# A change to a kernel

A Trainium2 kernel in raw Bass. Each change is traced through the code before it is run; then its result is given, and at the end why.

## The inputs

From the reference program:

~~~python
D_MODEL = 1024
BATCH = 1
SEQ = 256
DEPTH = 1
GRID_W = 64
CTX_LEN = 256
HEAD_DIM = 64
D_MIX = D_MODEL
NA_HEADS = (D_MIX // 2) // HEAD_DIM
NA_WIDTH = NA_HEADS * HEAD_DIM
NA_WIN_R = 8
NA_WIN_C = 16
DIFF_QK = HEAD_DIM
DIFF_V = 2 * DIFF_QK
DIFF_HEADS = (D_MIX - NA_WIDTH) // DIFF_V
DIFF_WIDTH = DIFF_HEADS * DIFF_V
DIFF_QK_WIDTH = 2 * DIFF_HEADS * DIFF_QK
QKV_WIDTH = 3 * NA_WIDTH + 2 * DIFF_QK_WIDTH + DIFF_WIDTH
Q_BLOCK = 128
ROPE_THETA = 10000.0
PEER_HEADS = 8
PEER_NKEYS = 128
PEER_EXPERTS = PEER_NKEYS * PEER_NKEYS
PEER_QDIM = 256
PEER_TOPK = 16
TOKEN_BLOCK = 128
N_MOD = 6
EPS = 1e-6
kernel_name = "hybrid_natten_diffattn_peer_block"
_drawn_inputs = setup_inputs
def setup_inputs(seed: int = 0) -> dict:
    key = jax.random.key(seed)
    ks = jax.random.split(key, 16)
    nrm = lambda k, shape, s: s * jax.random.normal(k, shape, jnp.float32)
    return {
        "x": nrm(ks[0], (BATCH, SEQ, D_MODEL), 1.0),
        "c": nrm(ks[1], (BATCH, D_MODEL), 1.0),
        "ctx": nrm(ks[2], (BATCH, CTX_LEN, D_MODEL), 1.0),
        "c_ctx": nrm(ks[3], (D_MODEL,), 1.0),
        "w_ada": nrm(ks[4], (DEPTH, D_MODEL, N_MOD * D_MODEL), 0.5 * D_MODEL ** -0.5),
        "b_ada": nrm(ks[5], (DEPTH, N_MOD * D_MODEL), 0.02),
        "g_norm": 1.0 + nrm(ks[6], (DEPTH, 4, D_MODEL), 0.02),
        "w_in": nrm(ks[7], (DEPTH, D_MODEL, QKV_WIDTH), D_MODEL ** -0.5),
        "na_rel_bias": nrm(ks[8], (DEPTH, NA_HEADS, 2 * NA_WIN_R - 1, 2 * NA_WIN_C - 1), 0.1),
        "diff_lambda": nrm(ks[9], (DEPTH, 4, DIFF_QK), 0.1),
        "diff_subln": 1.0 + nrm(ks[10], (DEPTH, DIFF_V), 0.02),
        "w_out": nrm(ks[11], (DEPTH, D_MIX, D_MODEL), D_MIX ** -0.5),
        "peer_wq": nrm(ks[12], (DEPTH, D_MODEL, PEER_HEADS * PEER_QDIM), D_MODEL ** -0.5),
        "peer_keys": nrm(ks[13], (DEPTH, PEER_HEADS, 2, PEER_NKEYS, PEER_QDIM // 2), (PEER_QDIM // 2) ** -0.5),
        "peer_u": nrm(ks[14], (DEPTH, PEER_EXPERTS, D_MODEL), D_MODEL ** -0.5),
        "peer_v": nrm(ks[15], (DEPTH, PEER_EXPERTS, D_MODEL), D_MODEL ** -0.5),
    }
def setup_inputs(seed=0):
    import zlib
    import numpy as np
    out = dict(_drawn_inputs(seed))
    spreads = {}
    factors = {'na_rel_bias': 3.813, 'diff_lambda': 2.72}
    for name, (base, spread) in spreads.items():
        noise = np.random.default_rng([zlib.crc32(name.encode()), seed]).standard_normal(out[name].shape)
        drawn = base * np.exp(spread * noise) if base else spread * noise
        out[name] = __import__('jax').numpy.asarray(drawn.astype(out[name].dtype))
    for name, factor in factors.items():
        out[name] = (out[name] * factor).astype(out[name].dtype)
    return out
~~~

## The kernel

This version passes the check below. Parts that the changes do not touch are left out, as marked.

~~~python
import concourse.bass as bass
from concourse import mybir
from contextlib import ExitStack, contextmanager
D = 1024
T = 256
CTX = 256
LC = T + CTX
P = 128
NC = D // P
HD = 64
GRID_W = 64
WIN_C = 16
WIN_R = 8
NA_HEADS = 8
DIFF_HEADS = 4
LAMBDA_INIT = 0.2
EPS = 1e-6
SCALE = HD ** -0.5
PH = 8
NK = 128
TOPK = 16
NMOD = 6
MASKED = -1e30
REMOVED = -3.0e38
PW = 1024
HALF = NK // 2
GATES0 = 84
KP0, QP0, VP0, WO0, WQ0, U0, V0 = 0, 8, 16, 24, 32, 48, 176
PIECES = 304
ADA_N = 256
ADA_BLOCKS = NMOD * D // ADA_N
ADA_FIRST = 2 * D // ADA_N
SH1, SC1, GT1, SH2, SC2, GT2 = (k * NC for k in range(NMOD))
C_ID, C_ONE, C_IOTA, C_PERM, C_SEL, C_I16, C_END = 0, 128, 256, 384, 512, 514, 530
S_B, S_G, S_LN, S_END = 0, 48, 80, 81
R_COS, R_SIN, R_MASK, R_LAM, R_END = 0, 256, 512, 768, 1024
class Steps:
    def __init__(self, eng, sem):
        self.eng, self.sem, self.n, self.local = eng, sem, 0, 0
    def add(self, ins):
        ins.then_inc(self.sem, 1)
        self.n = self.n + 1
        self.local += 1
    def wait(self):
        self.eng.wait_ge(self.sem, self.n)
    def link(self, ins):
        self.add(ins)
        self.wait()
    def drained(self):
        self.eng.drain()
@contextmanager
def repeat(eng, times, steps, per_time):
    base, local = steps.n, steps.local
    with eng.Fori(0, times) as i:
        steps.n = base + i * per_time
        yield i
    assert steps.local - local == per_time, (steps.local - local, per_time)
    steps.n = base + times * per_time
def program(nc, xT_d, cT_d, cst_d, small_d, tab_d, ada_d, bias_d, keys_d, stream_d, out_d):
    f32, f32r, u32 = mybir.dt.float32, mybir.dt.float32r, mybir.dt.uint32
    ALU = mybir.AluOpType
    ACT = mybir.ActivationFunctionType
    AX = mybir.AxisListType.X
    ds = bass.ds
    whole = ExitStack()
    with whole:
        def on(stack, name, shape, dt=f32):
            return stack.enter_context(nc.sbuf_tensor(name, shape, dt))
        def sem(name):
            return whole.enter_context(nc.semaphore(name))
        raw = on(whole, "raw", [P, 4, PW])
        hi = on(whole, "hi", [P, 2, PW], f32r)
        lo = on(whole, "lo", [P, 2, PW], f32r)
        x1T = on(whole, "x1T", [P, NC, T])
        cst = on(whole, "cst", [P, C_END])
        small = on(whole, "small", [P, S_END])
        mod = on(whole, "mod", [P, NMOD * NC, 2])
        gs = on(whole, "gs", [P, 2, NC, 2])
        gg = on(whole, "gg", [P, 2, NC])
        fin = on(whole, "fin", [P, 16])
        mhalf = on(whole, "mhalf", [P, 8])
        lng = on(whole, "lng", [P, 1])
        var = on(whole, "var", [P, 16])
        rms = on(whole, "rms", [P, 16])
        w_hi = on(whole, "w_hi", [P, 2, T], f32r)
        w_lo = on(whole, "w_lo", [P, 2, T], f32r)
        place1 = ExitStack()
        tok_hi = on(place1, "tok_hi", [P, NC, T], f32r)
        tok_lo = on(place1, "tok_lo", [P, NC, T], f32r)
        place1.close()
        x1n = on(whole, "x1n", [P, 2, D])
        ggB = on(whole, "ggB", [P, D])
        on(whole, "below_place2", [P, D])
        place2 = ExitStack()
        xT = on(place2, "xT", [P, NC, LC])
        kT = on(place2, "kT", [P, NC, LC])
        qraw = on(place2, "qraw", [P, 4, T])
        dvar = on(place2, "dvar", [P, 8])
        drms = on(place2, "drms", [P, 8])
        qz = on(place2, "qz", [P, 16, T])
        vN = on(place2, "vN", [P, 4, D])
        ada = on(place2, "ada", [P, 4, NC, ADA_N])
        cT = on(place2, "cT", [P, NC, 2])
        cS = on(place2, "cS", [P, NC, 32])
        rows = on(place2, "rows", [P, 2, ADA_N])
        turned = on(place2, "turned", [P, 2, T])
        diag = turned[:, :, :].rearrange("p a (b t) -> p (a b) t", t=P)
        rstd = on(place2, "rstd", [P, LC])
        tab = on(place2, "tab", [P, R_END])
        lamt = on(place2, "lamt", [P, 2, HD])
        lam = on(place2, "lam", [P, 4])
        mraw = on(place2, "mraw", [P, 4])
# ... lines 113 to 136 left out
        TAIL = 96
        late = ExitStack()
        on(late, "below_tail", [P, TAIL * T])
        sc = on(late, "sc", [P, 32, NK])
        sv = on(late, "sv", [P, 32, TOPK])
        si = on(late, "si", [P, 32, TOPK])
        work = on(late, "work", [P, 4, NK])
        m16 = on(late, "m16", [P, 4, TOPK])
        i16 = on(late, "i16", [P, 4, TOPK], u32)
        cand = on(late, "cand", [P, TOPK * TOPK])
        ab = on(late, "ab", [P, 2, TOPK], u32)
        abf = on(late, "abf", [P, 2, TOPK])
        eq = on(late, "eq", [P, 2, TOPK, TOPK])
        best = on(late, "best", [P, 2, PH, TOPK])
        ijs = on(late, "ijs", [P, 2, 2, PH, TOPK])
        gate = on(late, "gate", [P, 2 * PH, TOPK])
        gsum = on(late, "gsum", [P, 2 * PH])
        late.close()
        act_t = on(whole, "act_t", [P, NK, T])
        slot = on(whole, "slot", [P, 3, T])
        ohi = on(whole, "ohi", [P, 16, HALF])
        idx = on(whole, "idx", [P, 16])
        ghj = on(whole, "ghj", [P, 16, NK])
        fout = act_t[:, 0:16, :].rearrange("p (a c) t -> p a (c t)", a=4)
        PB = [whole.enter_context(nc.psum_tensor(f"PB{b}", [P, 512], f32)) for b in range(8)]
        x_loaded, c_loaded, cst_loaded, small_loaded, tab_loaded = map(
            sem, ["x_loaded", "c_loaded", "cst_loaded", "small_loaded", "tab_loaded"])
        bias_loaded, keys_loaded = sem("bias_loaded"), sem("keys_loaded")
        ada_first = [sem(f"ada_first{k}") for k in range(4)]
        ada_loaded = [sem(f"ada_loaded{k}") for k in range(4)]
        raw_loaded = [sem(f"raw_loaded{k}") for k in range(4)]
        hi_ready, lo_ready = sem("hi_ready"), sem("lo_ready")
        hi_used, piece_done = sem("hi_used"), sem("piece_done")
        dve_step, act_step, pool_step = sem("dve_step"), sem("act_step"), sem("pool_step")
        zeroed, silu_done = sem("zeroed"), sem("silu_done")
        xsq_done, xcol_done, xvar_ready, xrms_ready, xdiag_ready, xbc_done, xbc_copied = map(
            sem, ["xsq_done", "xcol_done", "xvar_ready", "xrms_ready", "xdiag_ready", "xbc_done", "xbc_copied"])
        xsum_ready, ysum_ready, x1sum_ready = map(sem, ["xsum_ready", "ysum_ready", "x1sum_ready"])
        ada_used, rows_ready, mod_summed, mod_ready = map(
            sem, ["ada_used", "rows_ready", "mod_summed", "mod_ready"])
        h_ready, h_hi_ready, h_lo_ready = sem("h_ready"), sem("h_hi_ready"), sem("h_lo_ready")
        kq_copied, v_copied = sem("kq_copied"), sem("v_copied")
        swapped, roped = sem("swapped"), sem("roped")
        lam_dot, lam_exp = sem("lam_dot"), sem("lam_exp")
        bias_ready = sem("bias_ready")
        scored, max_ready, exp_done, prob_ready = map(sem, ["scored", "max_ready", "exp_done", "prob_ready"])
        transposed, probT_ready, pv_done, att_copied = map(
            sem, ["transposed", "probT_ready", "pv_done", "att_copied"])
        dsq_done, dcol_done, dvar_ready, drms_ready, ddiag_ready, dbc_done, att_ready = map(
            sem, ["dsq_done", "dcol_done", "dvar_ready", "drms_ready", "ddiag_ready", "dbc_done", "att_ready"])
        tok_hi_ready, tok_lo_ready = sem("tok_hi_ready"), sem("tok_lo_ready")
        ysq_done, yg_ready, ycol_done, yvar_ready, yrms_ready, ydiag_ready, ybc_done, x1_ready = map(
            sem, ["ysq_done", "yg_ready", "ycol_done", "yvar_ready", "yrms_ready", "ydiag_ready", "ybc_done",
                  "x1_ready"])
        x1sq_done, x1col_done, x1var_ready, x1rms_ready, x1diag_ready, x1bc_done, h2_ready = map(
            sem, ["x1sq_done", "x1col_done", "x1var_ready", "x1rms_ready", "x1diag_ready", "x1bc_done",
                  "h2_ready"])
        q_copied, s_done, s_copied = sem("q_copied"), sem("s_done"), sem("s_copied")
        act_done = sem("act_done")
        best_ready, gexp_done, gate_ready, slotT_done, slot_ready = map(
            sem, ["best_ready", "gexp_done", "gate_ready", "slotT_done", "slot_ready"])
        ohi_ready, ghj_ready, gate_done, weighted = map(sem, ["ohi_ready", "ghj_ready", "gate_done", "weighted"])
        final_rows, final_rows_copied = sem("final_rows"), sem("final_rows_copied")
        w_hi_ready, w_lo_ready = sem("w_hi_ready"), sem("w_lo_ready")
        ftile_done, fsq_done, fvar_ready, frms_ready, y_ready, out_ready, out_stored = map(
            sem, ["ftile_done", "fsq_done", "fvar_ready", "frms_ready", "y_ready", "out_ready", "out_stored"])
        ident = cst[:, C_ID:C_ID + P]
        ones = cst[:, C_ONE:C_ONE + P]
        iota = cst[:, C_IOTA:C_IOTA + P]
        perm = cst[:, C_PERM:C_PERM + P]
        sel = cst[:, C_SEL:C_SEL + 2]
        iota16 = cst[:, C_I16:C_I16 + TOPK]
        units = [("d", h, t) for h in range(DIFF_HEADS) for t in range(2)]
        units += [("n", h, t) for h in range(NA_HEADS) for t in range(2)]
        maps_of, k = [], 0
        for kind, _, _ in units:
            n = 2 if kind == "d" else 1
            maps_of.append(list(range(k, k + n)))
            k += n
        N_UNITS = len(units)
        N_AHEADS = DIFF_HEADS + NA_HEADS
        def ada_bank(b):
            return 5 if b < ADA_FIRST and b % 2 else 6
        ATT_ORDER = [4, 5, 6, 7, 0, 1, 2, 3]
        unit_of_map = [u for u, ks in enumerate(maps_of) for _ in ks]
        QUADS = T // 4
        TWELVE_AT = [0, 1, 3, 4, 6, 7, 9, 10, 12]
        EIGHT_AT = [0, 2, 3, 5, 6, 7, 8]
        block = whole.enter_context(nc.Block())
        @block.sync
        def _(sp):
            def load(n, k):
                sp.dma_start(raw[:, k, :], stream_d[ds(n, 1), :, :].rearrange("a p w -> p (a w)")
                             ).then_inc(raw_loaded[k], 16)
            sp.wait_ge(ada_loaded[1], 16)
            for k in range(4):
                load(k, k)
            with sp.Fori(1, PIECES // 4) as i:
                for k in range(4):
                    sp.wait_ge(lo_ready, 4 * i + k - 3)
                    load(4 * i + k, k)
            for k in range(4):
                sp.wait_ge(out_ready, k + 1)
                sp.dma_start(out_d[0, (k // 2) * P:(k // 2 + 1) * P, (k % 2) * 512:(k % 2 + 1) * 512],
                             fout[:, k, 0:512]).then_inc(out_stored, 16)
            sp.wait_ge(out_stored, 64)
        @block.gpsimd
        def _(pool):
            own = Steps(pool, pool_step)
            def load_ada(b, k):
                pool.dma_start(ada[:, k, :, :],
                               ada_d[ds(b, 1), :, :].rearrange("a p (c n) -> p (a c) n", c=NC)
                               ).then_inc(ada_loaded[k], 16)
            def inverse_root(out, of, ready, count, done):
                pool.wait_ge(ready, count)
                nc.gpsimd.tensor_tensor(out, of, mhalf[:, 0:out.shape[1]], ALU.pow).then_inc(done, 1)
            own.link(nc.gpsimd.memset(mhalf[:, :], -0.5))
            for k in range(4):
                pool.wait_ge(ada_used, k + 1)
                load_ada(4 + k, k)
                if k == 1:
                    inverse_root(rms[:, 0:4], var[:, 0:4], xvar_ready, 4, xrms_ready)
            with pool.Fori(2, ADA_BLOCKS // 4) as i:
                for k in range(4):
                    pool.wait_ge(ada_used, 4 * i + k - 3)
                    load_ada(4 * i + k, k)
            pool.wait_ge(ada_used, ADA_BLOCKS)
            pool.dma_start(bias, bias_d).then_inc(bias_loaded, 16)
            pool.wait_ge(bias_loaded, 16)
            pool.wait_ge(tab_loaded, 16)
            nc.gpsimd.tensor_tensor(bias, bias, tab[:, None, R_MASK:R_MASK + T].to_broadcast([P, 16, T]),
                                    ALU.add).then_inc(bias_ready, 1)
            for d in range(DIFF_HEADS):
                inverse_root(drms[:, 2 * d:2 * d + 2], dvar[:, 2 * d:2 * d + 2], dvar_ready, 2 * d + 2, drms_ready)
            inverse_root(rms[:, 4:6], var[:, 4:6], yvar_ready, 2, yrms_ready)
            inverse_root(rms[:, 6:8], var[:, 6:8], x1var_ready, 2, x1rms_ready)
            pool.wait_ge(x1_ready, 4)
            pool.wait_ge(pv_done, N_AHEADS)
            pool.dma_start(keys[:, :, :], keys_d).then_inc(keys_loaded, 16)
            pool.wait_ge(slot_ready, 3)
            def one_hot(q, part, b):
                own.add(nc.gpsimd.tensor_copy(idx[:, 4 * b:4 * b + 4], slot[:, 0, ds(4 * q, 4)]))
                own.drained()
                for e in range(4 * b, 4 * b + 4):
                    nc.gpsimd.tensor_scalar(ohi[:, e, :], iota[:, HALF * part:HALF * (part + 1)], idx[:, e:e + 1],
                                            None, ALU.is_equal).then_inc(ohi_ready, 1)
            for part in range(2):
                for b in range(4):
                    if part:
                        pool.wait_ge(gate_done, QUADS - 3 + b)
                    one_hot(b, part, b)
                with repeat(pool, QUADS // 4 - 1, own, 4) as i:
                    for b in range(4):
                        pool.wait_ge(gate_done, QUADS * part + 4 * i + b + 1)
                        one_hot(4 * i + b + 4, part, b)
            inverse_root(rms[:, 8:10], fin[:, 4:6], fvar_ready, 1, frms_ready)
            pool.wait_ge(final_rows_copied, 6)
            for g in range(4):
                pool.wait_ge(y_ready, g + 1)
                nc.gpsimd.tensor_tensor(fout[:, g, 0:512], fout[:, g, 0:512],
                                        x1n[:, g // 2, (g % 2) * 512:(g % 2 + 1) * 512],
                                        ALU.add).then_inc(out_ready, 1)
        @block.scalar
        def _(act):
            def hi_of(m, turn, k):
                act.wait_ge(raw_loaded[k], 16 * turn + 16)
                if not (isinstance(m, int) and m < 2):
                    act.wait_ge(hi_used, m - 1)
                    act.wait_ge(lo_ready, m - 1)
                nc.scalar.copy(hi[:, k % 2, :], raw[:, k, :]).then_inc(hi_ready, 1)
            def lead(n):
                m = n + 2
                if m < PIECES:
                    hi_of(m, m // 4, m % 4)
# ... lines 311 to 329 left out
            for c in range(NC):
                act.wait_ge(h_ready, c + 1)
                nc.scalar.copy(h_hi[:, c, :], xn[:, c, :]).then_inc(h_hi_ready, 1)
            with act.Fori(0, 2) as i:
                for k in range(4):
                    n = 4 * i + k
                    hi_of(n + 2, i + (k + 2) // 4, (k + 2) % 4)
                    act.wait_ge(piece_done, n + 1)
                    nc.scalar.copy(kT[:, ds(n, 1), :].rearrange("p a t -> p (a t)"),
                                   PB[4 + k % 2][:, :]).then_inc(kq_copied, 1)
            act.wait_ge(zeroed, 2)
            for n in range(QP0, VP0):
                lead(n)
                act.wait_ge(piece_done, n + 1)
                src = PB[4 + n % 2]
                if n < QP0 + 4:
# ... lines 346 to 350 left out
            for g in range(2):
                for n in range(VP0 + 4 * g, VP0 + 4 * g + 4):
                    lead(n)
                act.wait_ge(piece_done, VP0 + 4 * g + 4)
                for tt in range(4):
                    nc.scalar.copy(vN[:, tt, 512 * g:512 * g + 512], PB[tt][:, :]).then_inc(v_copied, 1)
            act.wait_ge(lam_dot, 1)
            nc.scalar.activation(lam[:, 0:2], lam[:, 2:4], ACT.Exp).then_inc(lam_exp, 1)
            def exps(u):
                for k in maps_of[u]:
                    act.wait_ge(max_ready, k + 1)
                    if k >= 4:
                        act.wait_ge(prob_ready, unit_of_map[k - 4] + 1)
                    nc.scalar.activation(prob_e[:, k % 4, :], PB[k % 4][:, :], ACT.Exp,
                                         bias=nmax[:, k % 4:k % 4 + 1],
                                         scale=SCALE if units[u][0] == "d" else 1.0,
                                         accum_out=rsum[:, k % 4:k % 4 + 1]).then_inc(exp_done, 1)
            def attention_hi(first, last):
                for i in range(first, last):
                    if i < 4:
                        act.wait_ge(att_ready, i + 1)
                    else:
                        act.wait_ge(att_copied, DIFF_HEADS + 2 * (i - 3))
                    c = ATT_ORDER[i]
                    nc.scalar.copy(tok_hi[:, c, :], attf[:, c, :]).then_inc(tok_hi_ready, 1)
            exps(0)
            for u in range(N_UNITS):
                if u + 1 < N_UNITS:
                    exps(u + 1)
                act.wait_ge(transposed, u + 1)
                head, tile = u // 2, u % 2
                if head >= 2:
                    act.wait_ge(pv_done, head - 1)
                nc.scalar.copy(probT[:, head % 2, :, tile * P:(tile + 1) * P],
                               PB[4 + u % 2][:, :].rearrange("p (c q) -> p c q", c=4)
                               ).then_inc(probT_ready, 1)
# ... lines 387 to 398 left out
            for b in range(4):
                lead(WO0 + 2 * b)
                lead(WO0 + 2 * b + 1)
                act.wait_ge(piece_done, WO0 + 2 * b + 2)
                nc.scalar.activation(ysq[:, 2 * b:2 * b + 2, :].rearrange("p a t -> p (a t)"), PB[b][:, :],
                                     ACT.Square).then_inc(ysq_done, 1)
# ... lines 405 to 416 left out
            act.wait_ge(tok_lo_ready, 2 * NC)
            with act.Fori(0, 4) as i:
                for k in range(4):
                    n = WQ0 + 4 * i + k
                    hi_of(n + 2, WQ0 // 4 + i + (k + 2) // 4, (k + 2) % 4)
                    act.wait_ge(piece_done, n + 1)
                    nc.scalar.copy(qT[:, ds(4 * i + k, 1), :].rearrange("p a t -> p (a t)"),
                                   PB[6 + k % 2][:, 0:T]).then_inc(q_copied, 1)
# ... lines 425 to 428 left out
            def gelus(first, last):
                with act.Fori(first // 4, last // 4) as i:
                    for k in range(4):
                        n = U0 + 4 * i + k
                        hi_of(n + 2, U0 // 4 + i + (k + 2) // 4, (k + 2) % 4)
                        act.wait_ge(piece_done, n + 1)
                        nc.scalar.activation(act_t[:, ds(4 * i + k, 1), :].rearrange("p a t -> p (a t)"),
                                             PB[k % 2][:, 0:T], ACT.Gelu).then_inc(act_done, 1)
            gelus(0, GATES0 - 4)
            for n in range(U0 + GATES0 - 4, U0 + GATES0):
                lead(n)
                act.wait_ge(piece_done, n + 1)
                nc.scalar.activation(act_t[:, n - U0, :], PB[n % 2][:, 0:T], ACT.Gelu).then_inc(act_done, 1)
                if n == U0 + GATES0 - 4:
                    act.wait_ge(best_ready, 1)
                    nc.scalar.activation(gate[:, :, :], gate[:, :, :], ACT.Exp).then_inc(gexp_done, 1)
# ... lines 445 to 447 left out
            def weight_hi(i, k):
                nc.scalar.copy(w_hi[:, k % 2, :], act_t[:, ds(i, 1), :].rearrange("p a t -> p (a t)")
                               ).then_inc(w_hi_ready, 1)
            def value_step(m, turn, k):
                hi_of(m + 2, turn + (k + 2) // 4, (k + 2) % 4)
                act.wait_ge(piece_done, m + 1)
                weight_hi(m - V0 + 2, k)
            weight_hi(0, 0)
            weight_hi(1, 1)
            with act.Fori(V0 // 4, V0 // 4 + 15) as turn:
                for k in range(4):
                    value_step(4 * turn + k, turn, k)
            for n in range(V0 + 60, V0 + 68):
# ... lines 461 to 464 left out
                if g >= 0:
# ... lines 466 to 468 left out
                    nc.scalar.copy(dst, PB[4 + g % 2][:, :]).then_inc(final_rows_copied, 1)
            with act.Fori(V0 // 4 + 17, PIECES // 4 - 1) as turn:
                for k in range(4):
                    value_step(4 * turn + k, turn, k)
# ... lines 473 to 479 left out
        def _(dve):
            own = Steps(dve, dve_step)
            v = nc.vector
            def lo_of(m, k):
                dve.wait_ge(hi_ready, m + 1)
                if not (isinstance(m, int) and m < 2):
                    dve.wait_ge(piece_done, m - 1)
                v.tensor_tensor(lo[:, k % 2, :], raw[:, k, :], hi[:, k % 2, :].bitcast(f32),
                                ALU.subtract).then_inc(lo_ready, 1)
            def lead(n):
                if n + 2 < PIECES:
                    lo_of(n + 2, (n + 2) % 4)
            v.memset(cS[:, :, :], 0.0).then_inc(zeroed, 1)
            v.memset(qz[:, :, :], 0.0).then_inc(zeroed, 1)
            def modulation(first, last):
                own.link(v.tensor_tensor(mod[:, first:last, :],
                                         PB[7][:, 2 * first:2 * last].rearrange("p (c m) -> p c m", m=2),
                                         small[:, S_B + first:S_B + last, None].to_broadcast([P, last - first, 2]),
                                         ALU.add))
            def ada_rows(b):
                dve.wait_ge(ada_used, b + 1)
                if b >= 2:
                    dve.wait_ge(mod_summed, b - 1)
                v.tensor_copy(rows[:, b % 2, :], PB[ada_bank(b)][:, 0:ADA_N]).then_inc(rows_ready, 1)
            def add_squares(squares, b, ready):
                dve.wait_ge(ready, b + 1)
                own.link(v.tensor_tensor(squares[:, 0:2, :], squares[:, 0:2, :], squares[:, 2 * b:2 * b + 2, :],
                                         ALU.add))
            def fold_squares(squares, ready):
                v.tensor_tensor(squares[:, 0, :], squares[:, 0, :], squares[:, 1, :], ALU.add).then_inc(ready, 1)
# ... lines 510 to 514 left out
            def mean_squares(out, sums, n, ready):
                v.tensor_scalar(out, sums, 1.0 / n, EPS, ALU.mult, ALU.add).then_inc(ready, 1)
            def on_diagonal(columns, done, count, ready):
                dve.wait_ge(done, count)
                for e in range(columns.shape[1]):
                    ins = v.tensor_scalar(diag[:, e, :], ident, columns[:, e:e + 1], None, ALU.mult)
                ins.then_inc(ready, 1)
# ... lines 522 to 531 left out
            for b in range(6, ADA_FIRST):
                ada_rows(b)
            lo_of(0, 0)
            lo_of(1, 1)
            dve.wait_ge(mod_summed, ADA_FIRST)
            dve.wait_ge(small_loaded, 16)
# ... lines 538 to 541 left out
            def h_rest(c):
                dve.wait_ge(h_ready, c + 1)
                dve.wait_ge(h_hi_ready, c + 1)
                v.tensor_tensor(h_lo[:, c, :], xn[:, c, :], h_hi[:, c, :].bitcast(f32),
                                ALU.subtract).then_inc(h_lo_ready, 1)
            for c in range(NC):
                for s in range(2):
# ... lines 549 to 575 left out
            for n in range(KP0, QP0):
                lead(n)
                ada_rows(ADA_FIRST + n)
            with dve.Fori(QP0 // 4, VP0 // 4) as i:
                for k in range(4):
                    lo_of(4 * i + k + 2, (k + 2) % 4)
            dve.wait_ge(tab_loaded, 16)
            dve.wait_ge(kq_copied, 12)
# ... lines 584 to 597 left out
            own.add(v.tensor_scalar(lng[:, :], small[:, S_LN:S_LN + 1], 1.0 - LAMBDA_INIT, None, ALU.mult))
            pairs = tab[:, R_LAM:R_LAM + 4 * HD].rearrange("p (a b d) -> p a b d", a=2, b=2)
            own.link(v.tensor_tensor(lamt[:, :, :], pairs[:, :, 0, :], pairs[:, :, 1, :], ALU.mult))
            v.tensor_reduce(lam[:, 2:4], lamt[:, :, :], AX, ALU.add).then_inc(lam_dot, 1)
            dve.wait_ge(lam_exp, 1)
            own.link(v.tensor_tensor(lam[:, 2:3], lam[:, 1:2], lam[:, 0:1], ALU.subtract))
            own.link(v.tensor_scalar(lam[:, 2:3], lam[:, 2:3], -LAMBDA_INIT, None, ALU.add))
            def maxima(u):
                for k in maps_of[u]:
                    dve.wait_ge(scored, k + 1)
                    if units[u][0] == "d":
                        own.link(v.tensor_reduce(mraw[:, k % 4:k % 4 + 1], PB[k % 4][:, :], AX, ALU.max, negate=True))
                        v.tensor_scalar(nmax[:, k % 4:k % 4 + 1], mraw[:, k % 4:k % 4 + 1], SCALE, None,
                                        ALU.mult).then_inc(max_ready, 1)
                    else:
                        v.tensor_reduce(nmax[:, k % 4:k % 4 + 1], PB[k % 4][:, :], AX, ALU.max,
                                        negate=True).then_inc(max_ready, 1)
            def probabilities(u):
                ks = [k % 4 for k in maps_of[u]]
                dve.wait_ge(exp_done, maps_of[u][-1] + 1)
                if u >= 2:
                    dve.wait_ge(transposed, u - 1)
                for k in ks:
                    own.add(v.reciprocal(rinv[:, k:k + 1], rsum[:, k:k + 1]))
                own.wait()
                if units[u][0] == "d":
                    a, b = ks
                    own.link(v.tensor_tensor(rinv[:, b:b + 1], rinv[:, b:b + 1], lam[:, 2:3], ALU.mult))
                    own.link(v.tensor_scalar(prob_e[:, b, :], prob_e[:, b, :], rinv[:, b:b + 1], None, ALU.mult))
                    v.scalar_tensor_tensor(prob[:, u % 2, :], prob_e[:, a, :], rinv[:, a:a + 1], prob_e[:, b, :],
                                           ALU.mult, ALU.add).then_inc(prob_ready, 1)
                else:
                    a, = ks
                    v.tensor_scalar(prob[:, u % 2, :], prob_e[:, a, :], rinv[:, a:a + 1], None,
                                    ALU.mult).then_inc(prob_ready, 1)
            def copy_head(head):
                dve.wait_ge(pv_done, head + 1)
                if head < DIFF_HEADS:
                    dst, src = attf[:, 4 + head, :], PB[6 + head % 2][:, 0:T]
                else:
                    h = head - DIFF_HEADS
                    part = slice(HD * (h % 2), HD * (h % 2) + HD)
                    dst, src = attf[part, h // 2, :], PB[6 + head % 2][part, 0:T]
                v.tensor_copy(dst, src).then_inc(att_copied, 1)
            def attention_lo(first, last):
                for i in range(first, last):
                    dve.wait_ge(tok_hi_ready, i + 1)
                    c = ATT_ORDER[i]
                    v.tensor_tensor(tok_lo[:, c, :], attf[:, c, :], tok_hi[:, c, :].bitcast(f32),
                                    ALU.subtract).then_inc(tok_lo_ready, 1)
            maxima(0)
            for u in range(N_UNITS):
                if u + 1 < N_UNITS:
                    maxima(u + 1)
                probabilities(u)
                if u >= 3 and u % 2:
                    copy_head((u - 3) // 2)
                if u in (4, 6, 8, 10):
# ... lines 656 to 699 left out
            def h2_rest(c):
                dve.wait_ge(tok_hi_ready, NC + c + 1)
                v.tensor_tensor(tok_lo[:, c, :], ytmp[:, c, :], tok_hi[:, c, :].bitcast(f32),
                                ALU.subtract).then_inc(tok_lo_ready, 1)
            own.add(v.tensor_tensor(ytmp[:, 0, :], x1T[:, 0, :], PB[5][:, 0:T], ALU.mult))
            for c in range(NC):
                own.wait()
                if c + 1 < NC:
                    own.add(v.tensor_tensor(ytmp[:, c + 1, :], x1T[:, c + 1, :], PB[5][:, 0:T], ALU.mult))
                v.tensor_scalar(ytmp[:, c, :], ytmp[:, c, :], gs[:, 1, c, 0:1], mod[:, SH2 + c, 0:1],
                                ALU.mult, ALU.add).then_inc(h2_ready, 1)
                if c >= 2:
                    h2_rest(c - 2)
            h2_rest(NC - 2)
            h2_rest(NC - 1)
            with dve.Fori(WQ0 // 4, U0 // 4) as i:
                for k in range(4):
                    lo_of(4 * i + k + 2, (k + 2) % 4)
            def top16(values, between):
                rs = range(len(values))
                own.drained()
                for r in rs:
                    own.add(v.max(m16[:, r, 0:8], values[r]))
                between()
                own.drained()
                for r in rs:
                    own.add(v.max_index(i16[:, r, 0:8], m16[:, r, 0:8], values[r]))
                for r in rs:
                    own.add(v.match_replace(values[r], m16[:, r, 0:8], values[r], REMOVED))
                between()
                own.drained()
                for r in rs:
                    own.add(v.max(m16[:, r, 8:16], values[r]))
                between()
                own.drained()
                for r in rs:
                    own.add(v.max_index(i16[:, r, 8:16], m16[:, r, 8:16], values[r]))
            def pieces(n, ks):
                ks = iter(ks)
                def one():
                    k = next(ks, None)
                    if k is not None:
                        lo_of(n + 2 + k, (k + 2) % 4)
                return one
            dve.wait_ge(s_copied, 8)
            with repeat(dve, 8, own, 1 + 4 * 5 + 2) as i:
                one = pieces(U0 + 4 * i, range(4))
                one()
                own.add(v.tensor_copy(work[:, :, :], sc[:, ds(4 * i, 4), :]))
                top16([work[:, r, :] for r in range(4)], one)
                own.wait()
                own.add(v.tensor_copy(sv[:, ds(4 * i, 4), :], m16[:, :, :]))
                own.add(v.tensor_copy(si[:, ds(4 * i, 4), :], i16[:, :, :]))
            own.wait()
            for tile in range(2):
                with repeat(dve, 2, own, 4 * 13) as i:
                    for e in range(4):
                        h = 4 * i + e
                        row = 16 * tile + 2 * h
                        n = U0 + 32 + 24 * tile + 12 * i
                        one = pieces(n, range(3 * e, 3 * e + 3))
                        first = sv[:, ds(row, 1), :].rearrange("p a n -> p (a n)")
                        second = sv[:, ds(row + 1, 1), :].rearrange("p a n -> p (a n)")
                        own.add(v.tensor_tensor(cand[:, :].rearrange("p (a b) -> p a b", b=TOPK),
                                                first[:, :, None].to_broadcast([P, TOPK, TOPK]),
                                                second[:, None, :].to_broadcast([P, TOPK, TOPK]), ALU.add))
                        top16([cand[:, :]], one)
                        own.wait()
                        own.add(v.tensor_copy(best[:, tile, ds(h, 1), :].rearrange("p a n -> p (a n)"), m16[:, 0, :]))
                        own.add(v.tensor_scalar(ab[:, 0, :], i16[:, 0, :], 4, None, ALU.logical_shift_right))
                        own.link(v.tensor_scalar(ab[:, 1, :], i16[:, 0, :], TOPK - 1, None, ALU.bitwise_and))
                        own.link(v.tensor_copy(abf[:, :, :], ab[:, :, :]))
                        own.link(v.tensor_tensor(eq[:, :, :, :], abf[:, :, :, None].to_broadcast([P, 2, TOPK, TOPK]),
                                                 iota16[:, None, None, :].to_broadcast([P, 2, TOPK, TOPK]),
                                                 ALU.is_equal))
                        own.link(v.tensor_tensor(eq[:, :, :, :], eq[:, :, :, :],
                                                 si[:, ds(row, 2), None, :].to_broadcast([P, 2, TOPK, TOPK]),
                                                 ALU.mult))
                        own.add(v.tensor_reduce(ijs[:, tile, :, ds(h, 1), :].rearrange("p s a n -> p s (a n)"),
                                                eq[:, :, :, :], AX, ALU.add))
            own.wait()
            all_best = best[:, :, :, :].rearrange("p t h k -> p (t h) k")
            v.tensor_tensor(gate[:, :, :], all_best, all_best[:, :, 0:1].to_broadcast([P, 2 * PH, TOPK]),
                            ALU.subtract).then_inc(best_ready, 1)
            lead(U0 + GATES0 - 4)
            lead(U0 + GATES0 - 3)
            dve.wait_ge(gexp_done, 1)
            own.link(v.tensor_reduce(gsum[:, :], gate[:, :, :], AX, ALU.add))
            own.link(v.reciprocal(gsum[:, :], gsum[:, :]))
            v.tensor_tensor(gate[:, :, :], gate[:, :, :], gsum[:, :, None].to_broadcast([P, 2 * PH, TOPK]),
                            ALU.mult).then_inc(gate_ready, 1)
            lead(U0 + GATES0 - 2)
            lead(U0 + GATES0 - 1)
            dve.wait_ge(slotT_done, 1)
            for s in range(3):
                src = PB[2] if s < 2 else PB[3]
                v.tensor_copy(slot[:, s, :], src[:, (s % 2) * T:(s % 2 + 1) * T]).then_inc(slot_ready, 1)
            def gate_rows(q, b):
                for e in range(4):
                    v.tensor_scalar(ghj[:, 4 * b + e, :], iota, slot[:, 1, ds(4 * q + e, 1)],
                                    slot[:, 2, ds(4 * q + e, 1)], ALU.is_equal, ALU.mult).then_inc(ghj_ready, 1)
            def weigh(q, part, b):
                dve.wait_ge(gate_done, QUADS * part + q + 1)
                cells = act_t[:, HALF * part:HALF * (part + 1), ds(4 * q, 4)].rearrange("p i t -> p t i")
                v.tensor_tensor(cells, PB[4 + b][:, 0:4 * HALF].rearrange("p (t i) -> p t i", t=4), cells,
                                ALU.mult).then_inc(weighted, 1)
            def quad(q, part, b, ahead=True):
                weigh(q, part, b)
                if ahead:
                    gate_rows(q + 4, b)
            dve.wait_ge(slot_ready, 3)
            for b in range(4):
                gate_rows(b, b)
            with dve.Fori(0, 5) as i:
                for k in range(8):
                    lo_of(U0 + GATES0 + 8 * i + k + 2, (k + 2) % 4)
                    for e in range(TWELVE_AT[k], TWELVE_AT[k + 1]):
                        quad(12 * i + e, 0, e % 4)
            for k in range(4):
                lead(U0 + NK - 4 + k)
                quad(QUADS - 4 + k, 0, k, ahead=False)
            def weight_lo(i, k):
                dve.wait_ge(w_hi_ready, i + 1)
                v.tensor_tensor(w_lo[:, k % 2, :], act_t[:, ds(i, 1), :].rearrange("p a t -> p (a t)"),
                                w_hi[:, k % 2, :].bitcast(f32), ALU.subtract).then_inc(w_lo_ready, 1)
            def value_step(m, k):
                lo_of(m + 2, (k + 2) % 4)
                dve.wait_ge(piece_done, m + 1)
                weight_lo(m - V0 + 2, k)
            weight_lo(0, 0)
            weight_lo(1, 1)
            for b in range(4):
                dve.wait_ge(gate_done, QUADS - 3 + b)
                gate_rows(b, b)
            with dve.Fori(0, 14) as i:
                for k in range(4):
                    value_step(V0 + 4 * i + k, k)
                    quad(4 * i + k, 1, k)
            for k in range(8):
                value_step(V0 + 56 + k, k % 4)
                if k < 6:
                    for e in range(EIGHT_AT[k], EIGHT_AT[k + 1]):
                        quad(56 + e, 1, e % 4, ahead=e < 4)
            with dve.Fori(V0 // 4 + 16, PIECES // 4 - 1) as turn:
                for k in range(4):
                    value_step(4 * turn + k, k)
# ... lines 846 to 858 left out
        def _(pe):
            mm = nc.tensor.matmul
            hi_c = hi[:, :, :].rearrange("p s (c n) -> p s c n", n=P)
            lo_c = lo[:, :, :].rearrange("p s (c n) -> p s c n", n=P)
            def weights_piece(n, k, right_hi, right_lo, out, order=range(NC), right_ready=None):
                pe.wait_ge(hi_ready, n + 1)
                for i, c in enumerate(order):
                    if right_ready:
# ... lines 867 to 870 left out
                last.then_inc(hi_used, 1)
                pe.wait_ge(lo_ready, n + 1)
                for i, c in enumerate(order):
                    last = mm(out, lo_c[:, k % 2, c, :], right_hi[:, c, :], start=False, stop=(i == NC - 1))
                last.then_inc(piece_done, 1)
            def ada_block(b, k):
                pe.wait_ge(*(ada_first[k], 16) if b < 4 else (ada_loaded[k], 16 * (b // 4)))
                if b >= 2:
                    pe.wait_ge(rows_ready, b - 1 if b < ADA_FIRST else b)
                for c in range(NC):
                    g = c % 4
                    last = mm(PB[ada_bank(b)][32 * g:32 * g + 32, 0:ADA_N], cS[:, c, :], ada[:, k, c, :],
                              start=(c < 4), stop=(c >= 4))
                last.then_inc(ada_used, 1)
            def ada_sum(b):
                pe.wait_ge(rows_ready, b + 1)
                for e in range(ADA_N // P):
                    col = 2 * (b * (ADA_N // P) + e)
                    last = mm(PB[7][:, col:col + 2], rows[:, b % 2, e * P:(e + 1) * P], sel, start=True, stop=True)
                last.then_inc(mod_summed, 1)
# ... lines 891 to 895 left out
            def column_sums(tiles, bank, squares, ready, done):
                pe.wait_ge(ready, 1)
                for tt in range(tiles):
                    mm(PB[bank + tt][:, 0:1], squares[:, 0, tt * P:(tt + 1) * P], ones[:, 0:1],
                       start=True, stop=True).then_inc(done, 1)
            def broadcast(out, n, ready, done):
                pe.wait_ge(ready, 1)
                mm(out[:, 0:n], ones, diag[:, 0:n // P, :].rearrange("p a t -> p (a t)"), start=True,
                   stop=True).then_inc(done, 1)
# ... lines 905 to 921 left out
            ada_sum(QP0 + ADA_FIRST - 1)
            with pe.Fori(QP0 // 2, VP0 // 2) as i:
                for k in range(2):
                    pe.wait_ge(kq_copied, 2 * i + k - 1)
                    weights_piece(2 * i + k, k, h_hi[:, :, 0:T], h_lo[:, :, 0:T], PB[4 + k][:, 0:T])
            def exchange(g):
                pe.wait_ge(kq_copied, 16)
                if g >= 2:
                    pe.wait_ge(roped, g - 1)
                for e in range(2):
                    j = 2 * (g % 2) + e
                    last = mm(PB[4 + g % 2][:, e * T:(e + 1) * T], perm, kT[:, j, 0:T] if g < 2 else qraw[:, j, :],
                              start=True, stop=True)
                last.then_inc(swapped, 1)
            for g in range(2):
                for p in range(4):
                    n = VP0 + 4 * g + p
                    wide = [t[:, n % 2, :].rearrange("p (c n) -> p c n", c=2) for t in (hi, lo)]
                    pe.wait_ge(hi_ready, n + 1)
                    for tt in range(4):
                        if p == 0 and g:
                            pe.wait_ge(v_copied, tt + 1)
                        for e in range(2):
# ... lines 945 to 949 left out
                    last.then_inc(hi_used, 1)
                    pe.wait_ge(lo_ready, n + 1)
                    for tt in range(4):
                        for e in range(2):
                            c = 2 * p + e
                            last = mm(PB[tt][:, :], h_hi[:, c, tt * P:(tt + 1) * P], wide[1][:, e, :],
                                      start=False, stop=(c == NC - 1))
                    last.then_inc(piece_done, 1)
                    if g == 0 and p in (0, 3):
                        exchange(p // 3 * 2)
                        exchange(p // 3 * 2 + 1)
# ... lines 961 to 965 left out
            def scores(u):
                kind, head, tile = units[u]
                for m, k in enumerate(maps_of[u]):
                    if k >= 4:
# ... lines 970 to 974 left out
                    else:
                        chunk, q = 4 + head // 2, 2 * DIFF_HEADS + head
                    left = qz[:, q, tile * P:(tile + 1) * P]
                    if kind == "d":
                        last = mm(out[:, :], left, kT[:, chunk, :], start=True, stop=True)
                    else:
                        mm(out[:, T:LC], left, kT[:, chunk, T:LC], start=True, stop=True)
                        mm(out[:, 0:T], left, kT[:, chunk, 0:T], start=True, stop=False)
                        pe.wait_ge(bias_ready, 1)
                        last = mm(out[:, 0:T], ident, bias[:, 2 * head + tile, :], start=False, stop=True)
                    last.then_inc(scored, 1)
            def attend(head):
# ... lines 987 to 1009 left out
            for u in range(N_UNITS):
# ... lines 1011 to 1026 left out
                if u in (7, 9, 11, 13):
# ... lines 1028 to 1031 left out
                    mm(PB[6 + (d + 1) % 2][:, 0:T], ones, diag[:, 0:2, :].rearrange("p a t -> p (a t)"),
                       start=True, stop=True).then_inc(dbc_done, 1)
                if u >= 2 and u % 2 == 0:
                    attend(u // 2 - 1)
            attend(N_AHEADS - 1)
# ... lines 1037 to 1047 left out
            for k in range(2):
                weights_piece(WQ0 + k, k, tok_hi[:, :, :], tok_lo[:, :, :], PB[6 + k][:, 0:T],
                              right_ready=None if k else ((tok_hi_ready, NC), (tok_lo_ready, NC)))
            with pe.Fori(1, 8) as i:
                for k in range(2):
                    pe.wait_ge(q_copied, 2 * i + k - 1)
# ... lines 1054 to 1056 left out
            for g in range(8):
                if g >= 4:
                    pe.wait_ge(s_copied, g - 3)
                for e in range(4):
                    row = 4 * g + e
                    tile, hp = row // 16, row % 16
                    last = mm(PB[g % 4][:, e * NK:(e + 1) * NK], qT[:, hp, tile * P:(tile + 1) * P],
                              keys[:, hp, :], start=True, stop=True)
                last.then_inc(s_done, 1)
            def expert_rows(first, last):
                with pe.Fori(first // 2, last // 2) as i:
                    for k in range(2):
                        expert_row(2 * i + k, k)
            def expert_row(i, k):
                pe.wait_ge(act_done, i - 1)
                weights_piece(U0 + i, k, tok_hi[:, :, :], tok_lo[:, :, :], PB[k % 2][:, 0:T])
            def gate_quad(q, part, b):
                if not (isinstance(q, int) and q < 4 and not part):
                    pe.wait_ge(weighted, QUADS * part + q - 3)
                for e in range(4):
                    pe.wait_ge(ohi_ready, T * part + 4 * q + e + 1)
                    pe.wait_ge(ghj_ready, T * part + 4 * q + e + 1)
                    last = mm(PB[4 + b][:, e * HALF:(e + 1) * HALF], ghj[:, 4 * b + e, :], ohi[:, 4 * b + e, :],
                              start=True, stop=True)
                last.then_inc(gate_done, 1)
            pe.wait_ge(s_copied, 8)
            for k in range(2):
                weights_piece(U0 + k, k, tok_hi[:, :, :], tok_lo[:, :, :], PB[k][:, 0:T])
            expert_rows(2, GATES0)
            pe.wait_ge(gate_ready, 1)
            for s in range(3):
                for tile in range(2):
                    if s < 2:
                        src = ijs[:, tile, s, :, :].rearrange("p h k -> p (h k)")
# ... lines 1091 to 1109 left out
            def final_row(g):
                if g >= 2:
                    pe.wait_ge(final_rows_copied, g - 1)
                for e in range(4):
                    c = 4 * (g % 2) + e
                    out = PB[4 + g % 2][:, e * P:(e + 1) * P]
                    if g < 4:
                        last = nc.tensor.transpose(out, x1T[:, c, (g // 2) * P:(g // 2 + 1) * P], ident)
                    else:
                        last = mm(out, gg[:, 1, c:c + 1].to_broadcast([P, P]), ident, start=True, stop=True)
                last.then_inc(final_rows, 1)
            def value_piece(n, i, k, first=False):
                wide = [t[:, k, :].rearrange("p (c n) -> p c n", c=2) for t in (hi, lo)]
                pe.wait_ge(hi_ready, n + 1)
                pe.wait_ge(w_hi_ready, i + 1)
                pe.wait_ge(w_lo_ready, i + 1)
# ... lines 1126 to 1130 left out
                last.then_inc(hi_used, 1)
                pe.wait_ge(lo_ready, n + 1)
                for tt in range(2):
                    for e in range(2):
                        last = mm(PB[2 * tt + e][:, :], w_hi[:, k, tt * P:(tt + 1) * P], wide[1][:, e, :],
                                  start=False, stop=False)
                last.then_inc(piece_done, 1)
            def last_piece(k):
                wide = [t[:, k, :].rearrange("p (c n) -> p c n", c=2) for t in (hi, lo)]
                for ready, count in ((hi_ready, PIECES), (lo_ready, PIECES), (w_hi_ready, NK), (w_lo_ready, NK)):
                    pe.wait_ge(ready, count)
                for tt in range(2):
                    for w, right in ((w_hi, 0), (w_lo, 0), (w_hi, 1)):
                        for e in range(2):
                            last = mm(PB[2 * tt + e][:, :], w[:, k, tt * P:(tt + 1) * P], wide[right][:, e, :],
                                      start=False, stop=(right == 1))
                    last.then_inc(ftile_done, 1)
            def value_row(i, k):
                value_piece(V0 + i, i, k % 2)
# ... lines 1150 to 1196 left out
def kernel(**inputs):
# ... lines 1198 to 1201 left out
    def columns(w):
        return w.reshape(NC, P, -1, P).transpose(2, 1, 0, 3).reshape(-1, P, PW)
    def wide(w):
        return w.reshape(4, 2, P, 512).transpose(0, 2, 1, 3).reshape(4, P, PW)
# ... lines 1206 to 1232 left out
    args = [nc.dram_tensor(k, x.shape, mybir.dt.float32, kind="ExternalInput").ap() for k, x in arrays.items()]
    out = nc.dram_tensor("out_dram", (1, T, D), mybir.dt.float32, kind="ExternalOutput").ap()
# ... lines 1235 to 1238 left out
~~~

## The check

Each version is built for the chip and then run in the instruction-level simulator with its race detector on. The run must end, and the outputs must be finite and agree with the reference within bounds. A version can fail by a data race, a semaphore race, a deadlock, NaN or inf, wrong values, a read of memory that it has not written, or a refusal by the build. The simulator fills memory that was never written with NaN and refuses most reads of bytes that still belong to an earlier tile.

## Change 1, to the kernel above

~~~diff
--- before.py
+++ after.py
@@ -219,6 +219,7 @@
             return 5 if b < ADA_FIRST and b % 2 else 6
         ATT_ORDER = [4, 5, 6, 7, 0, 1, 2, 3]
         unit_of_map = [u for u, ks in enumerate(maps_of) for _ in ks]
+        SELECT = 80
         QUADS = T // 4
         TWELVE_AT = [0, 1, 3, 4, 6, 7, 9, 10, 12]
         EIGHT_AT = [0, 2, 3, 5, 6, 7, 8]
@@ -273,6 +274,14 @@
             pool.wait_ge(x1_ready, 4)
             pool.wait_ge(pv_done, N_AHEADS)
             pool.dma_start(keys[:, :, :], keys_d).then_inc(keys_loaded, 16)
+            with pool.Fori(0, SELECT // 4) as i:
+                for k in (3, 5):
+                    m = U0 + 4 * i + k
+                    pool.wait_ge(hi_ready, m + 1)
+                    pool.wait_ge(piece_done, m - 1)
+                    pool.wait_ge(lo_ready, m)
+                    nc.gpsimd.tensor_tensor(lo[:, k % 2, :], raw[:, k % 4, :], hi[:, k % 2, :].bitcast(f32),
+                                            ALU.subtract).then_inc(lo_ready, 1)
             pool.wait_ge(slot_ready, 3)
             def one_hot(q, part, b):
                 own.add(nc.gpsimd.tensor_copy(idx[:, 4 * b:4 * b + 4], slot[:, 0, ds(4 * q, 4)]))
@@ -735,10 +744,11 @@
                 for r in rs:
                     own.add(v.max_index(i16[:, r, 8:16], m16[:, r, 8:16], values[r]))
             def pieces(n, ks):
-                ks = iter(ks)
+                ks = iter(k for k in ks if k % 2 == 0)
                 def one():
                     k = next(ks, None)
                     if k is not None:
+                        dve.wait_ge(lo_ready, n + 2 + k)
                         lo_of(n + 2 + k, (k + 2) % 4)
                 return one
             dve.wait_ge(s_copied, 8)
~~~

### Trace

1. The hunks in order.
   - Hunk 1 adds the constant `SELECT = 80`.
   - Hunk 2 adds a Pool loop of 20 trips, after the `keys` DMA and before `pool.wait_ge(slot_ready, 3)`. It reads `raw` and `hi`, writes `lo`, waits on `hi_ready`, `piece_done` and `lo_ready`, and increments `lo_ready`.
   - Hunk 3 filters `pieces` to even k and adds a `lo_ready` wait on the Vector queue before `lo_of`.

2. Which pieces does Pool take? With `U0 = 48`, `m = U0 + 4 * i + k`: trip 0 gives 51 and 53, trip 10 gives 91 and 93, trip 19 gives 127 and 129. These are all the odd pieces from 51 to 129. Slots for 51 are raw 3, hi 1, lo 1; for 53 raw 1, hi 1, lo 1. Both match m % 4 and m % 2.

3. Which pieces remain on Vector? The first select loop has n = 48 + 4i and kept k = 0, 2, giving 50, 52, ..., 80. The tile loops have n = 80, 92, 104, 116. The ranges 0-2, 3-5, 6-8, 9-11 keep {0,2}, {4}, {6,8}, {10}, so n = 80 gives 82 to 92 and n = 116 gives 118 to 128. The earlier loop over `WQ0 // 4, U0 // 4` ends at 49. Thus 50 to 129 are each covered once. Each `one` is called at least as often as it has items, and `lo_of` is not counted by `own`, so the `repeat` assertions hold.

4. Are the new operands legal on Pool? All three are SBUF, 128 partitions by 1024, elementwise subtract. The Trainium skill's GPSIMD page bars only PSUM and has the ordinary elementwise path compute in fp32. Nothing printed points to a refusal.

5. Is the entry into the alternation ordered? Pool at 51 waits `lo_ready` 51, which needs pieces 0 to 50, all from Vector. Vector at 52 runs `dve.wait_ge(lo_ready, n + 2 + k)` = 52, which needs Pool's 51. At a middle pair, Pool 91 waits 91 and Vector 92 waits 92. Each producer waits for every earlier increment, so counts name pieces exactly through this stretch.

6. Are the buffers free for Pool? `hi_ready` m + 1 makes `hi` present. `piece_done` m - 1 means piece m - 2, the former user of that `lo` slot, has finished. The scalar queue's `hi_of(m + 2)` waits `lo_ready` m + 1, so it leaves `hi` alone until Pool has read it, provided that count really includes piece m. The raw reload relies on the same count.

7. Can it lock? Pool 51 needs pieces 48 and 49, which need no result of Pool's new loop. `slot_ready` comes from Vector only after the gates, and pieces up to 131 need Pool only to 129, all ahead of that wait. No cycle appears.

8. What about the exit? After the tile loops Vector runs `lead(U0 + GATES0 - 4)` = `lead(128)`, hence `lo_of(130, 2)`. This call goes through `lead`, not `pieces`, so the new wait is absent. Its waits are `hi_ready` 131 and `piece_done` 129.
   - `piece_done` 129 says piece 128 is finished; that piece waited `lo_ready` 129, i.e. pieces 0 to 128.
   - `hi_ready` 131 comes from `hi_of(130)`, which waits `hi_used` 129 and `lo_ready` 129.
   Neither needs Pool's subtraction for 129. Could another wait order it? Vector's last select wait is `lo_ready` 128, for piece 128. The `best_ready` subtraction waits only on Vector's own steps. None reaches Pool 129.

9. Pool's increment for 129 and Vector's for 130 therefore start from the same count 129, unordered. The matmul side for piece 129 runs `pe.wait_ge(lo_ready, n + 1)` = 130: either increment can meet it. If Vector's arrives first, the matmuls read `lo[:, 1]` still holding piece 127's remainder or being written. `hi_of(131)` and raw load 133 also wait for 130, so they could overwrite what Pool is reading.

10. Is this hidden by timing? Vector has several operations between piece 128 and `lead(128)`, so Pool may well finish first, but no wait makes that so. A data race on `lo`, `hi` or `raw` follows from the same hole; its cause and first visible form is the `lo_ready` count of 130 with two possible senders.

11. Forecast: entry, slots and coverage hold, and the ranking fault is at the hand-back, where a wait on `lo_ready` can be met by different engines' increments. A semaphore race is expected ahead of the consequent data race.

Verdict before the run: it fails with a semaphore race (chance of passing: 8 in 100).

### Result

The version failed with a semaphore race.

~~~text
SemaphoreRace: DVE (I-2936) increments semaphore 120:lo_ready from 130 to 131 and is not ordered after SP (I-7927)'s wait for it >= 130, which can be met by Pool (I-214) (incremented it to 130) and also by this update: on hardware the wait may pass after either.
~~~

## Trying a fix

Steps 8 and 9 found this fault. I-214 is Pool's subtraction for piece 129, I-2936 is Vector's for piece 130 from `lead(128)`, and SP's wait for 130 guards load 133. Vector needs a `lo_ready` wait for 130 before that lead; later increments are all Vector's.

~~~diff
--- before.py
+++ after.py
@@ -792,4 +792,5 @@
             v.tensor_tensor(gate[:, :, :], all_best, all_best[:, :, 0:1].to_broadcast([P, 2 * PH, TOPK]),
                             ALU.subtract).then_inc(best_ready, 1)
+            dve.wait_ge(lo_ready, U0 + GATES0 - 2)
             lead(U0 + GATES0 - 4)
             lead(U0 + GATES0 - 3)
~~~

The wait for 48 + 84 - 2 = 130 puts Vector's increment to 131 after Pool's to 130, so every wait for 130 has one sender. Pool needs only `hi_ready` 130 and `piece_done` 128 for piece 129, and `best_ready` is already sent, so no cycle appears. The entry and the middle pairs are chained already. The remaining risk is a fault elsewhere that the race report hid; it looks small. Chance of passing: 88 in 100.

The patched version passed the check.

The run bears out that ordering Vector's piece 130 behind Pool's piece 129 was what was missing; it was not run on a chip. The wait cures the fault. It gives up the overlap of those two subtractions and keeps Pool's share whole. "Pool needs only `hi_ready` 130 and `piece_done` 128" is false: `pool.wait_ge(lo_ready, m)` also asks for 129, which Vector's piece 128 supplies ahead of the new wait. No other printed place needs mending.

## Why change 1 failed

The deciding rule: where every increment is 1, as on `lo_ready`, an increment that a wait did not count is safe only when it is ordered after that wait or after the increments the wait counted. Before the change the printed lines sent `lo_ready` from Vector's queue alone, so each increment followed the ones before it.

A chip could be harmed (not run): were Vector first, the load of 133 could overwrite `raw` slot 1 under Pool's read, and the matmuls of 129 could read `lo` slot 1 early.

The trace in hindsight. Steps 8 and 9 decided it, and both hold: step 8 found the path through `lead` that the new wait misses, and step 9 named count 130 and, among its waiters, the raw load of 133, which fits the SP wait in the message. Step 10's remark that Pool may well finish first is a guess about timing; the order in the message agrees with it for that run. The data race named in steps 9 and 10 was not reported separately; the patched version does not have it, since Vector's increment for piece 130 now follows Pool's for 129.

To carry over. When a second engine takes over part of a stream counted in steps of 1 on one semaphore, check the first increment after the shared stretch ends: every call path that sends it, here `lead`, has to be ordered behind the other engine's last increment or behind each wait that counts that last increment and not this one.
